# Rewrite of the masked prefix-sum and projection kernel as hand-synchronised engine programs with length-dependent loads

A Trainium2 kernel in Tile, reviewed for correctness before it was run.

## The reference

~~~python
import numpy as np
def setup_inputs():
    B, S, D = 8, 8192, 512
    return {
        "x": np.random.randn(B, S, D).astype(np.float32),
        "lengths": np.random.randint(16, S, size=(B,)).astype(np.int64),
        "w": np.random.randn(D, D).astype(np.float32),
    }
def reference(x, lengths, w):
    B, S, D = x.shape
    pos = np.arange(S)[None, :, None]
    mask = (pos < lengths[:, None, None]).astype(np.float32)
    masked = x * mask
    cs = np.cumsum(masked, axis=1)
    midpoints = (lengths // 2).clip(0)
    b_idx = np.arange(B)
    mid_features = cs[b_idx, midpoints, :]
    return np.matmul(mid_features[:, None, :], w).squeeze(1).astype(np.float32)
import numpy as _np_drawn
_drawn = setup_inputs
def setup_inputs():
    _np_drawn.random.seed(118111574)
    return _drawn()
~~~

## The kernel before

This version passed the check below.

~~~python
from contextlib import ExitStack
import concourse.bass as bass
import concourse.tile as tile
from concourse import bass_utils, mybir
from concourse._compat import with_exitstack
@with_exitstack
def kernel_body(
    ctx: ExitStack,
    tc: tile.TileContext,
    x: bass.AP,
    lengths: bass.AP,
    w: bass.AP,
    out: bass.AP,
):
    nc = tc.nc
    import concourse.bass as _b
    _b.log.warn_once_per_call_stack = lambda *a, **k: None
    ctx.enter_context(nc.allow_non_contiguous_dma(reason="meta"))
    B, S, D = x.shape
    assert D == 512 and B == 8
    SM = S // 2
    NCH = SM // 128
    G = 4
    NGRP = NCH // G
    f32 = mybir.dt.float32
    bf16 = mybir.dt.bfloat16
    f32r = mybir.dt.float32r
    i32 = mybir.dt.int32
    sb = ctx.enter_context(tc.tile_pool(name="sb", bufs=12))
    sc = ctx.enter_context(tc.tile_pool(name="sc", bufs=1))
    pp = ctx.enter_context(tc.tile_pool(name="pp", bufs=4, space=bass.MemoryType.PSUM))
    dp = ctx.enter_context(tc.tile_pool(name="dp", bufs=1, space=bass.MemoryType.DRAM))
    lens_i = sc.tile([1, 2 * B], i32)
    lsrc = lengths.tensor.reshape([B]).bitcast(i32).ap().rearrange("(o t) -> o t", o=1)
    nc.sync.dma_start(out=lens_i[:, :], in_=lsrc)
    mid_i = sc.tile([1, B], i32)
    nc.vector.tensor_scalar(out=mid_i[:], in0=lens_i[:, ::2], scalar1=1, scalar2=None,
                            op0=mybir.AluOpType.logical_shift_right)
    mid_f = sc.tile([1, B], f32)
    nc.vector.tensor_copy(out=mid_f[:], in_=mid_i[:])
    mid_bc = sc.tile([128, B], f32)
    nc.gpsimd.partition_broadcast(mid_bc[:], mid_f[:])
    iota_t = sc.tile([128, NCH], f32)
    nc.gpsimd.iota(iota_t[:], pattern=[[128, NCH]], base=0, channel_multiplier=1,
                   allow_small_or_imprecise_dtypes=True)
    mask_t = sc.tile([128, B, NCH], bf16)
    for b in range(B):
        nc.vector.tensor_scalar(out=mask_t[:, b, :], in0=iota_t[:],
                                scalar1=mid_bc[:, b:b + 1], scalar2=None,
                                op0=mybir.AluOpType.is_le)
    mf_sb = sc.tile([1, B, D], f32)
    xr = x.rearrange("b (ng g p) d -> b ng p g d", p=128, g=G)
    for b in range(B):
        ps = pp.tile([1, D], f32, tag="ps")
        for ng in range(NGRP):
            xt = sb.tile([128, G, D], f32, tag="xt")
            nc.sync.dma_start(out=xt[:], in_=xr[b, ng])
            xb = sb.tile([128, G, D], bf16, tag="xb")
            nc.vector.tensor_copy(out=xb[:], in_=xt[:])
            for g in range(G):
                c = ng * G + g
                nc.tensor.matmul(out=ps[:], lhsT=mask_t[:, b, c:c + 1], rhs=xb[:, g, :],
                                 start=(c == 0), stop=(c == NCH - 1))
        nc.vector.tensor_copy(out=mf_sb[:, b, :], in_=ps[:])
    mf_dram = dp.tile([1, B, D], f32)
    nc.sync.dma_start(out=mf_dram[:], in_=mf_sb[:])
    mf_t = sc.tile([128, 4, B], f32)
    for b in range(B):
        nc.sync.dma_start(out=mf_t[:, :, b],
                          in_=mf_dram[:, b, :].rearrange("o (kc p) -> (o p) kc", p=128))
    ps_out = pp.tile([B, D], f32)
    for kc in range(4):
        wt = sb.tile([128, D], f32)
        nc.sync.dma_start(out=wt[:], in_=w[kc * 128:(kc + 1) * 128, :])
        nc.tensor.matmul(out=ps_out[:], lhsT=mf_t[:, kc, :], rhs=wt[:],
                         start=(kc == 0), stop=(kc == 3))
    out_sb = sc.tile([B, D], f32)
    nc.vector.tensor_copy(out=out_sb[:], in_=ps_out[:])
    nc.sync.dma_start(out=out[:], in_=out_sb[:])
_INS = ['x', 'lengths', 'w']
_OUTS = [((8, 512), 'float32')]
def kernel(**inputs):
    import numpy as _np
    import concourse.bacc as _bacc
    import concourse.tile as _tile
    from concourse import mybir as _mybir
    from concourse.bass_utils import run_bass_kernel_spmd as _run
    nc = _bacc.Bacc("TRN2", target_bir_lowering=False, num_devices=1)
    arrays, args = {}, []
    for name in _INS:
        a = _np.ascontiguousarray(inputs[name])
        if a.dtype.kind in "iu":
            a = a.astype(_np.int64)
        arrays[f"in_{name}_dram"] = a
        args.append(nc.dram_tensor(f"in_{name}_dram", a.shape, _mybir.dt.from_np(a.dtype), kind="ExternalInput").ap())
    for i, (shape, dtype) in enumerate(_OUTS):
        dt = _mybir.dt.from_np(_np.dtype(dtype))
        args.append(nc.dram_tensor(f"out_{i}_dram", shape, dt, kind="ExternalOutput").ap())
    with _tile.TileContext(nc) as tc:
        kernel_body(tc, *args)
    r = _run(nc, [arrays], core_ids=[0])
    got = tuple(r.results[0][f"out_{i}_dram"] for i in range(len(_OUTS)))
    return got[0]
~~~

## The change

The kernel reads the rows each batch needs, `n = min(length // 2 + 1, length)` rows, split into whole 512-row blocks plus remainders of 256, 128 and up to 127 rows, the last rounded up to a multiple of 32. Each engine runs its own program inside one critical section, with explicit semaphores and register-driven branches. The row sums go through fp32 matmuls in four column tiles of the tensor engine, accumulating in one PSUM bank. Fold matmuls then add and transpose the four partial sums, and column-tiled matmuls apply `w`.

~~~diff
--- before.py
+++ after.py
@@ -1,9 +1,14 @@
 from contextlib import ExitStack
 import concourse.bass as bass
 import concourse.tile as tile
-from concourse import bass_utils, mybir
+from concourse import mybir
 from concourse._compat import with_exitstack
+F32 = mybir.dt.float32
+I32 = mybir.dt.int32
+ALU = mybir.AluOpType
+ds = bass.ds
+P = 128
 @with_exitstack
 def kernel_body(
     ctx: ExitStack,
     tc: tile.TileContext,
@@ -12,72 +17,197 @@
     w: bass.AP,
     out: bass.AP,
 ):
     nc = tc.nc
-    import concourse.bass as _b
-    _b.log.warn_once_per_call_stack = lambda *a, **k: None
-    ctx.enter_context(nc.allow_non_contiguous_dma(reason="meta"))
+    ctx.enter_context(nc.allow_non_contiguous_dma(reason="lengths"))
     B, S, D = x.shape
-    assert D == 512 and B == 8
-    SM = S // 2
-    NCH = SM // 128
     G = 4
-    NGRP = NCH // G
-    f32 = mybir.dt.float32
-    bf16 = mybir.dt.bfloat16
-    f32r = mybir.dt.float32r
-    i32 = mybir.dt.int32
-    sb = ctx.enter_context(tc.tile_pool(name="sb", bufs=12))
-    sc = ctx.enter_context(tc.tile_pool(name="sc", bufs=1))
-    pp = ctx.enter_context(tc.tile_pool(name="pp", bufs=4, space=bass.MemoryType.PSUM))
-    dp = ctx.enter_context(tc.tile_pool(name="dp", bufs=1, space=bass.MemoryType.DRAM))
-    lens_i = sc.tile([1, 2 * B], i32)
-    lsrc = lengths.tensor.reshape([B]).bitcast(i32).ap().rearrange("(o t) -> o t", o=1)
-    nc.sync.dma_start(out=lens_i[:, :], in_=lsrc)
-    mid_i = sc.tile([1, B], i32)
-    nc.vector.tensor_scalar(out=mid_i[:], in0=lens_i[:, ::2], scalar1=1, scalar2=None,
-                            op0=mybir.AluOpType.logical_shift_right)
-    mid_f = sc.tile([1, B], f32)
-    nc.vector.tensor_copy(out=mid_f[:], in_=mid_i[:])
-    mid_bc = sc.tile([128, B], f32)
-    nc.gpsimd.partition_broadcast(mid_bc[:], mid_f[:])
-    iota_t = sc.tile([128, NCH], f32)
-    nc.gpsimd.iota(iota_t[:], pattern=[[128, NCH]], base=0, channel_multiplier=1,
-                   allow_small_or_imprecise_dtypes=True)
-    mask_t = sc.tile([128, B, NCH], bf16)
-    for b in range(B):
-        nc.vector.tensor_scalar(out=mask_t[:, b, :], in0=iota_t[:],
-                                scalar1=mid_bc[:, b:b + 1], scalar2=None,
-                                op0=mybir.AluOpType.is_le)
-    mf_sb = sc.tile([1, B, D], f32)
-    xr = x.rearrange("b (ng g p) d -> b ng p g d", p=128, g=G)
-    for b in range(B):
-        ps = pp.tile([1, D], f32, tag="ps")
-        for ng in range(NGRP):
-            xt = sb.tile([128, G, D], f32, tag="xt")
-            nc.sync.dma_start(out=xt[:], in_=xr[b, ng])
-            xb = sb.tile([128, G, D], bf16, tag="xb")
-            nc.vector.tensor_copy(out=xb[:], in_=xt[:])
-            for g in range(G):
-                c = ng * G + g
-                nc.tensor.matmul(out=ps[:], lhsT=mask_t[:, b, c:c + 1], rhs=xb[:, g, :],
-                                 start=(c == 0), stop=(c == NCH - 1))
-        nc.vector.tensor_copy(out=mf_sb[:, b, :], in_=ps[:])
-    mf_dram = dp.tile([1, B, D], f32)
-    nc.sync.dma_start(out=mf_dram[:], in_=mf_sb[:])
-    mf_t = sc.tile([128, 4, B], f32)
-    for b in range(B):
-        nc.sync.dma_start(out=mf_t[:, :, b],
-                          in_=mf_dram[:, b, :].rearrange("o (kc p) -> (o p) kc", p=128))
-    ps_out = pp.tile([B, D], f32)
-    for kc in range(4):
-        wt = sb.tile([128, D], f32)
-        nc.sync.dma_start(out=wt[:], in_=w[kc * 128:(kc + 1) * 128, :])
-        nc.tensor.matmul(out=ps_out[:], lhsT=mf_t[:, kc, :], rhs=wt[:],
-                         start=(kc == 0), stop=(kc == 3))
-    out_sb = sc.tile([B, D], f32)
-    nc.vector.tensor_copy(out=out_sb[:], in_=ps_out[:])
-    nc.sync.dma_start(out=out[:], in_=out_sb[:])
+    BLK = P * G
+    NB = S // 2 // BLK
+    KC = D // P
+    STEP = 32
+    xf = x.rearrange("b s d -> (b s) d")
+    lens_words = lengths.tensor.reshape([B]).bitcast(I32).ap().rearrange("(o t) -> o t", o=1)
+    ctx.enter_context(tc.tile_critical(no_gpsimd_drain=True))
+    def sb(name, shape, dt=F32):
+        return ctx.enter_context(nc.sbuf_tensor(name, shape, dt))
+    def ps(name, shape):
+        return ctx.enter_context(nc.psum_tensor(name, shape, F32))
+    def sem(name):
+        return tc.alloc_semaphore(name)
+    xt = sb("xt", [P, 2, NB, G, D])
+    rem = sb("rem", [P, B, G, D])
+    wt = sb("wt", [P, KC, D])
+    lens = sb("lens", [P, 2 * B], I32)
+    cnt = sb("cnt", [P, B], I32)
+    cap = sb("cap", [P, B], I32)
+    row = sb("row", [P, 1], I32)
+    mask = sb("mask", [P, B, B])
+    sel = sb("sel", [P, 2 * B - 1])
+    zero = sb("zero", [1, D])
+    fold_i = sb("fold_i", [P, B], I32)
+    fold = sb("fold", [P, B])
+    s_sb = sb("s_sb", [P, D])
+    mf_sb = sb("mf_sb", [P, KC, B])
+    o_sb = sb("o_sb", [P, P])
+    s_ps = ps("s_ps", [P, D])
+    mf_ps = ps("mf_ps", [P, D])
+    o_ps = ps("o_ps", [P, D])
+    s_full = [[sem(f"full{b}_{k}") for k in range(NB)] for b in range(B)]
+    s_rem = [[sem(f"rem{b}_{k}") for k in range(3)] for b in range(B)]
+    s_free = [sem(f"free{b}") for b in range(B)]
+    s_w, s_len, s_out = sem("w"), sem("len"), sem("out")
+    s_pool, s_dve, s_dve2, s_pe = sem("pool"), sem("dve"), sem("dve2"), sem("pe")
+    def counts(eng):
+        regs = [eng.alloc_register(f"n_{eng.engine.name}_{i}") for i in range(2 * B)]
+        eng.load(regs, lens_words)
+        for b in range(B):
+            length, n = regs[2 * b], regs[2 * b + 1]
+            eng.reg_alu(n, length, 1, ALU.logical_shift_right)
+            eng.reg_alu(n, n, 1, ALU.add)
+            eng.reg_alu(n, n, length, ALU.min)
+        return regs[1::2], regs[0]
+    def whole_blocks(eng, n, body, k=0):
+        if k < NB:
+            with eng.If_cmp(n, BLK * (k + 1), "IS_GE"):
+                body(k)
+                whole_blocks(eng, n, body, k + 1)
+    block = ctx.enter_context(nc.Block(no_gpsimd_drain=True))
+    @block.sync
+    def _(sp):
+        ns, t = counts(sp)
+        for b in range(B):
+            def load_block(k):
+                if b >= 2:
+                    with sp.If_cmp(ns[b - 2], BLK * (k + 1), "IS_GE"):
+                        sp.wait_ge(s_free[b - 2], k + 1)
+                sp.dma_start(
+                    out=xt[:, b % 2, k],
+                    in_=x[b, k * BLK:(k + 1) * BLK].rearrange("(p g) d -> p g d", g=G),
+                ).then_inc(s_full[b][k], 16)
+            whole_blocks(sp, ns[b], load_block)
+        def rows(b, first, count):
+            return xf[ds(sp.snap(first) + b * S, count)]
+        sp.wait_ge(s_pool, 1)
+        for b in range(B):
+            base = sp.alloc_register(f"base{b}")
+            sp.reg_alu(t, ns[b], 256, ALU.bitwise_and)
+            with sp.If_cmp(t, 1, "IS_GE"):
+                sp.reg_alu(base, ns[b], ~(2 * 256 - 1), ALU.bitwise_and)
+                sp.dma_start(
+                    out=rem[:, b, 0:2],
+                    in_=rows(b, base, 256).rearrange("(p g) d -> p g d", g=2),
+                ).then_inc(s_rem[b][0], 16)
+            sp.reg_alu(t, ns[b], 128, ALU.bitwise_and)
+            with sp.If_cmp(t, 1, "IS_GE"):
+                sp.reg_alu(base, ns[b], ~(2 * 128 - 1), ALU.bitwise_and)
+                sp.dma_start(out=rem[:, b, 2], in_=rows(b, base, 128)).then_inc(s_rem[b][1], 16)
+            sp.reg_alu(t, ns[b], 127, ALU.bitwise_and)
+            sp.reg_alu(base, ns[b], ~127, ALU.bitwise_and)
+            def load_last(lo, hi):
+                if hi - lo == STEP:
+                    sp.dma_start(out=rem[:hi, b, 3], in_=rows(b, base, hi)).then_inc(s_rem[b][2], 16)
+                    return
+                mid = (lo + hi) // 2
+                with sp.If_cmp(t, mid, "IS_GT"):
+                    load_last(mid, hi)
+                with sp.Else():
+                    load_last(lo, mid)
+            with sp.If_cmp(t, 1, "IS_GE"):
+                load_last(0, 128)
+        sp.wait_ge(s_dve, 4)
+        for j in range(0, 4, 2):
+            sp.dma_start(out=out[:, j * P:(j + 1) * P], in_=o_sb[32 * j:32 * j + B]).then_inc(s_out, 16)
+        sp.wait_ge(s_out, 64)
+    @block.scalar
+    def _(act):
+        act.dma_start(out=lens[:], in_=lens_words.to_broadcast((P, 2 * B))).then_inc(s_len, 16)
+        act.dma_start(out=wt[:], in_=w.rearrange("(kc p) d -> p kc d", p=P)).then_inc(s_w, 16)
+        act.wait_ge(s_dve, 4)
+        for j in range(1, 4, 2):
+            act.dma_start(out=out[:, j * P:(j + 1) * P], in_=o_sb[32 * j:32 * j + B]).then_inc(s_out, 16)
+    @block.gpsimd
+    def _(pool):
+        pool.memset(rem[:, :, 3], 0.0).then_inc(s_pool, 1)
+        pool.iota(row[:], pattern=[[0, 1]], base=0, channel_multiplier=1)
+        pool.iota(fold_i[:], pattern=[[-1, B]], base=128, channel_multiplier=1).then_inc(s_pool, 1)
+    @block.vector
+    def _(dve):
+        dve.memset(sel[:], 0.0)
+        dve.memset(zero[:], 0.0)
+        dve.memset(mask[:], 0.0)
+        dve.memset(sel[:, B - 1:B], 1.0).then_inc(s_dve, 1)
+        dve.wait_ge(s_len, 16)
+        dve.tensor_scalar(out=cnt[:], in0=lens[:, ::2], scalar1=1, scalar2=None,
+                          op0=ALU.logical_shift_right)
+        dve.tensor_scalar(out=cap[:], in0=cnt[:], scalar1=1, scalar2=None, op0=ALU.add)
+        dve.tensor_tensor(out=cnt[:], in0=cap[:], in1=lens[:, ::2], op=ALU.min)
+        dve.tensor_scalar(out=cap[:], in0=cnt[:], scalar1=127, scalar2=None, op0=ALU.bitwise_and)
+        dve.wait_ge(s_pool, 2)
+        dve.tensor_tensor(out=mask[:].rearrange("p a b -> p (a b)")[:, ::B + 1], in0=cap[:],
+                          in1=row[:].to_broadcast((P, B)), op=ALU.is_gt)
+        dve.tensor_scalar(out=cnt[:], in0=fold_i[:], scalar1=31, scalar2=None, op0=ALU.bitwise_and)
+        dve.tensor_scalar(out=fold[:], in0=cnt[:], scalar1=0, scalar2=None,
+                          op0=ALU.is_equal).then_inc(s_dve, 1)
+        dve.wait_ge(s_pe, 1)
+        dve.tensor_copy(out=s_sb[:], in_=s_ps[:]).then_inc(s_dve, 1)
+        dve.wait_ge(s_pe, 2)
+        dve.tensor_copy(out=mf_sb[:].rearrange("p a b -> p (a b)"), in_=mf_ps[:, :KC * B]).then_inc(s_dve2, 1)
+        dve.wait_ge(s_pe, 3)
+        dve.tensor_copy(out=o_sb[:], in_=o_ps[:, :P]).then_inc(s_dve, 1)
+    @block.tensor
+    def _(pe):
+        ns, t = counts(pe)
+        def add(j, weights, rows):
+            return pe.matmul(s_ps[32 * j:32 * j + weights.shape[-1]], lhsT=weights, rhs=rows,
+                             start=False, stop=False, skip_group_check=True,
+                             tile_position=(0, 32 * j))
+        pe.wait_ge(s_dve, 1)
+        for j in range(4):
+            pe.matmul(s_ps[32 * j:32 * j + 32], lhsT=zero[:, :32], rhs=zero[:],
+                      start=True, stop=False, skip_group_check=True, tile_position=(0, 32 * j))
+        for b in range(B):
+            one = sel[:, B - 1 - b:2 * B - 1 - b]
+            def add_block(k):
+                pe.wait_ge(s_full[b][k], 16)
+                for j in range(G):
+                    mm = add(j, one, xt[:, b % 2, k, j])
+                mm.then_inc(s_free[b], 1)
+            whole_blocks(pe, ns[b], add_block)
+        pe.wait_ge(s_dve, 2)
+        for b in range(B):
+            one = sel[:, B - 1 - b:2 * B - 1 - b]
+            pe.reg_alu(t, ns[b], 256, ALU.bitwise_and)
+            with pe.If_cmp(t, 1, "IS_GE"):
+                pe.wait_ge(s_rem[b][0], 16)
+                for j in range(2):
+                    add(j, one, rem[:, b, j])
+            pe.reg_alu(t, ns[b], 128, ALU.bitwise_and)
+            with pe.If_cmp(t, 1, "IS_GE"):
+                pe.wait_ge(s_rem[b][1], 16)
+                add(2, one, rem[:, b, 2])
+            pe.reg_alu(t, ns[b], 127, ALU.bitwise_and)
+            with pe.If_cmp(t, 1, "IS_GE"):
+                pe.wait_ge(s_rem[b][2], 16)
+                add(3, mask[:, b], rem[:, b, 3])
+        for j in range(4):
+            mm = pe.matmul(s_ps[32 * j:32 * j + 32], lhsT=zero[:, :32], rhs=zero[:],
+                           start=False, stop=True, skip_group_check=True,
+                           tile_position=(0, 32 * j))
+        mm.then_inc(s_pe, 1)
+        pe.wait_ge(s_dve, 3)
+        for kc in range(KC):
+            mm = pe.matmul(mf_ps[:, kc * B:(kc + 1) * B], lhsT=s_sb[:, kc * P:(kc + 1) * P],
+                           rhs=fold[:], start=True, stop=True)
+        mm.then_inc(s_pe, 1)
+        pe.wait_ge(s_dve2, 1)
+        pe.wait_ge(s_w, 16)
+        for kc in range(KC):
+            for j in range(4):
+                mm = pe.matmul(o_ps[32 * j:32 * j + B, :P], lhsT=mf_sb[:, kc],
+                               rhs=wt[:, kc, j * P:(j + 1) * P],
+                               start=(kc == 0), stop=(kc == KC - 1), tile_position=(0, 32 * j))
+        mm.then_inc(s_pe, 1)
 _INS = ['x', 'lengths', 'w']
 _OUTS = [((8, 512), 'float32')]
 def kernel(**inputs):
     import numpy as _np
~~~

## The check

The check is the build for the chip, then a run in the instruction-level simulator with its race detector on. The run must end, and the outputs must be finite and agree with the reference within bounds. The ways it can end:

A. it passes
B. a data race: two accesses to the same memory (SBUF, PSUM or DRAM) that nothing orders, a PSUM bank conflict among them
C. a semaphore race: a wait that different increments can meet, or an increment or clear that is not ordered with a wait and can change what the wait sees
D. deadlock or hang: instructions wait on each other for ever, whether the build finds the cycle, the simulator stops, or the run times out
E. NaN or inf turns up in an output or on the way
F. wrong values: finite, but they differ from the reference by more than the check allows
G. a read of memory that was never written or still holds another tile's data, or an access out of bounds
H. the build refuses the kernel: no space, an operand or instruction that the hardware rules do not allow, or a check of the builder such as low-precision accumulation
I. the chip stops the program with an error

## The review, before the run

**Row arithmetic.** `n` lies in 9..4096. Whole blocks cover `n & ~511`. The 256 piece starts at `n & ~511`, the 128 piece at `n & ~255` and the last piece at `n & ~127`, so the pieces tile exactly. `load_last` picks 32, 64, 96 or 128 rows, always at least `n & 127`. `mask` is `cap > row` on the diagonal `[:, ::B + 1]`. Rows not loaded are zero from `pool.memset(rem[:, :, 3], 0.0)`, and `sp.wait_ge(s_pool, 1)` orders that memset before the DMA. Safe.

**Space.** `xt` 128 KiB, `rem` 64 KiB, `wt` 8 KiB and about 5.2 KiB of small tensors come to roughly 205 KiB per partition. The Trainium skill's SBUF page gives about 208 KiB usable. PSUM uses three banks. The kernel allocates 64+24+8+7 = 103 semaphores.

**Semaphores.** `s_full` and `s_rem` have one DMA each, and SP and PE take the same branches from the same lengths. `s_dve` gets four increments, all from DVE: sel, fold, s_sb, o_sb. The waits for 1 to 4 match. `s_pe` reaches 3 and `s_pool` 2. `s_out` gets four DMAs of 16, and the only wait is for 64. No cycle: for its loads SP waits only on PE work for earlier batches and on `s_pool`, which GpSimd raises without waiting.

**`xt` reuse.** Slot `(b % 2, k)` is guarded by `sp.wait_ge(s_free[b - 2], k + 1)`, only if batch b-2 used block k.
- If b-2 has at least one block, the wait at k=0 shows that PE has passed all of b-4, so later k are covered.
- If b-2 has none (length below 1022, about 12%), only the b-1 load's wait on b-3 protects b-4's slot.
- With b-3 or b-1 also empty, and b-4 and b non-empty, nothing orders the overwrite. That is about 6% of random length sets.

**`s_ps`.** Zero matmuls with `start=True` cover all 32 partitions of each quadrant, so every later `start=False` adds onto a defined value. The Trainium skill's PSUM page puts the clear at bank × written quadrants, so the four starts do not disturb each other. DVE reads only after `s_pe` reaches 1.

**`mf_ps` and `o_ps`.** `mf_ps` columns are single-matmul groups. `o_ps` interleaves four groups, each in its own quadrant, so `start=(kc == 0)` clears only its own. PE and DVE never share a bank unordered.

**Unwritten PSUM.** The `o_ps` matmuls write partitions 32j..32j+7, yet `tensor_copy(out=o_sb[:], in_=o_ps[:, :P])` copies all 128. The other 96 partitions hold NaN fill. They belong to `o_sb` rows that no output DMA reads (`o_sb[32 * j:32 * j + B]`). A per-instruction NaN check would still object.

**DVE chain.** `cnt` → `cap` → `cnt` → `cap` → `mask`, and `cnt` → `fold`, run with no wait on a DVE semaphore between dependent operations. The Trainium skill's VectorE page reports stale same-engine reads on silicon without a semaphore. If the race detector orders one engine's instructions by program order, this passes. If it models the pipeline, it is a race. This place deserves the least trust.

**Layouts and numerics.** `sel[:, B-1-b:2*B-1-b]` puts the one in column b. `fold` is one where p mod 32 equals b, with base 128 keeping the masked value positive. `mf_sb[:, kc]` matches `wt`'s `(kc p)` split. All matmuls are fp32, tighter than the earlier bf16 path.

**Build.** Less certain builder points are the negative immediates in `reg_alu` and `ds` on an unbounded snapped value. Neither contradicts a stated rule.

Semaphore counts, indices and accumulation all close. The open points depend on checker strictness or unlucky lengths.

A 0.49, B 0.25, C 0.03, D 0.02, E 0.08, F 0.03, G 0.05, H 0.04, I 0.01

Forecast: A.

## The result

The version failed with a data race.

~~~text
RaceCondition: Single-core race (core 0)
WRITE(sel) without proper synchronization with prior op WRITE(sel) which is DVE instruction #1, but this WRITE is only synchronized with DVE instructions through #0.
Prior Instruction I-1048 : DVE Memset out=[dt.float32@sel_set:[[15, 128], [1, 15]]] mode=Const constant=0 
Current Instruction I-1051 : DVE Memset out=[dt.float32@sel_set+7:[[15, 128], [1, 1]]] mode=Const constant=1065353216  update:S[dve]++1
~~~

## The repair

A later version passed the same check. Against the failing version:

~~~diff
--- before.py
+++ after.py
@@ -56,7 +56,7 @@
     s_rem = [[sem(f"rem{b}_{k}") for k in range(3)] for b in range(B)]
     s_free = [sem(f"free{b}") for b in range(B)]
     s_w, s_len, s_out = sem("w"), sem("len"), sem("out")
-    s_pool, s_dve, s_dve2, s_pe = sem("pool"), sem("dve"), sem("dve2"), sem("pe")
+    s_pool, s_dve, s_pe = sem("pool"), sem("dve"), sem("pe")
     def counts(eng):
         regs = [eng.alloc_register(f"n_{eng.engine.name}_{i}") for i in range(2 * B)]
         eng.load(regs, lens_words)
@@ -71,6 +71,7 @@
             with eng.If_cmp(n, BLK * (k + 1), "IS_GE"):
                 body(k)
                 whole_blocks(eng, n, body, k + 1)
+    DVE_SEL, DVE_MASK = 3, 12
     block = ctx.enter_context(nc.Block(no_gpsimd_drain=True))
     @block.sync
     def _(sp):
@@ -114,7 +115,7 @@
                     load_last(lo, mid)
             with sp.If_cmp(t, 1, "IS_GE"):
                 load_last(0, 128)
-        sp.wait_ge(s_dve, 4)
+        sp.wait_ge(s_dve, DVE_MASK + 3)
         for j in range(0, 4, 2):
             sp.dma_start(out=out[:, j * P:(j + 1) * P], in_=o_sb[32 * j:32 * j + B]).then_inc(s_out, 16)
         sp.wait_ge(s_out, 64)
@@ -122,7 +123,7 @@
     def _(act):
         act.dma_start(out=lens[:], in_=lens_words.to_broadcast((P, 2 * B))).then_inc(s_len, 16)
         act.dma_start(out=wt[:], in_=w.rearrange("(kc p) d -> p kc d", p=P)).then_inc(s_w, 16)
-        act.wait_ge(s_dve, 4)
+        act.wait_ge(s_dve, DVE_MASK + 3)
         for j in range(1, 4, 2):
             act.dma_start(out=out[:, j * P:(j + 1) * P], in_=o_sb[32 * j:32 * j + B]).then_inc(s_out, 16)
     @block.gpsimd
@@ -132,28 +133,39 @@
         pool.iota(fold_i[:], pattern=[[-1, B]], base=128, channel_multiplier=1).then_inc(s_pool, 1)
     @block.vector
     def _(dve):
-        dve.memset(sel[:], 0.0)
-        dve.memset(zero[:], 0.0)
-        dve.memset(mask[:], 0.0)
-        dve.memset(sel[:, B - 1:B], 1.0).then_inc(s_dve, 1)
+        done = 0
+        def step(do, *args, **kw):
+            nonlocal done
+            if done:
+                dve.wait_ge(s_dve, done)
+            do(*args, **kw).then_inc(s_dve, 1)
+            done += 1
+        step(dve.memset, zero[:], 0.0)
+        step(dve.memset, sel[:], 0.0)
+        step(dve.memset, sel[:, B - 1:B], 1.0)
+        assert done == DVE_SEL
+        step(dve.memset, mask[:], 0.0)
+        step(dve.memset, o_ps[:, :P], 0.0)
         dve.wait_ge(s_len, 16)
-        dve.tensor_scalar(out=cnt[:], in0=lens[:, ::2], scalar1=1, scalar2=None,
-                          op0=ALU.logical_shift_right)
-        dve.tensor_scalar(out=cap[:], in0=cnt[:], scalar1=1, scalar2=None, op0=ALU.add)
-        dve.tensor_tensor(out=cnt[:], in0=cap[:], in1=lens[:, ::2], op=ALU.min)
-        dve.tensor_scalar(out=cap[:], in0=cnt[:], scalar1=127, scalar2=None, op0=ALU.bitwise_and)
+        step(dve.tensor_scalar, out=cnt[:], in0=lens[:, ::2], scalar1=1, scalar2=None,
+             op0=ALU.logical_shift_right)
+        step(dve.tensor_scalar, out=cap[:], in0=cnt[:], scalar1=1, scalar2=None, op0=ALU.add)
+        step(dve.tensor_tensor, out=cnt[:], in0=cap[:], in1=lens[:, ::2], op=ALU.min)
+        step(dve.tensor_scalar, out=cap[:], in0=cnt[:], scalar1=127, scalar2=None,
+             op0=ALU.bitwise_and)
         dve.wait_ge(s_pool, 2)
-        dve.tensor_tensor(out=mask[:].rearrange("p a b -> p (a b)")[:, ::B + 1], in0=cap[:],
-                          in1=row[:].to_broadcast((P, B)), op=ALU.is_gt)
-        dve.tensor_scalar(out=cnt[:], in0=fold_i[:], scalar1=31, scalar2=None, op0=ALU.bitwise_and)
-        dve.tensor_scalar(out=fold[:], in0=cnt[:], scalar1=0, scalar2=None,
-                          op0=ALU.is_equal).then_inc(s_dve, 1)
+        step(dve.tensor_tensor, out=mask[:].rearrange("p a b -> p (a b)")[:, ::B + 1], in0=cap[:],
+             in1=row[:].to_broadcast((P, B)), op=ALU.is_gt)
+        step(dve.tensor_scalar, out=cnt[:], in0=fold_i[:], scalar1=31, scalar2=None,
+             op0=ALU.bitwise_and)
+        step(dve.tensor_scalar, out=fold[:], in0=cnt[:], scalar1=0, scalar2=None, op0=ALU.is_equal)
+        assert done == DVE_MASK
         dve.wait_ge(s_pe, 1)
-        dve.tensor_copy(out=s_sb[:], in_=s_ps[:]).then_inc(s_dve, 1)
+        step(dve.tensor_copy, out=s_sb[:], in_=s_ps[:])
         dve.wait_ge(s_pe, 2)
-        dve.tensor_copy(out=mf_sb[:].rearrange("p a b -> p (a b)"), in_=mf_ps[:, :KC * B]).then_inc(s_dve2, 1)
+        step(dve.tensor_copy, out=mf_sb[:].rearrange("p a b -> p (a b)"), in_=mf_ps[:, :KC * B])
         dve.wait_ge(s_pe, 3)
-        dve.tensor_copy(out=o_sb[:], in_=o_ps[:, :P]).then_inc(s_dve, 1)
+        step(dve.tensor_copy, out=o_sb[:], in_=o_ps[:, :P])
     @block.tensor
     def _(pe):
         ns, t = counts(pe)
@@ -161,7 +173,7 @@
             return pe.matmul(s_ps[32 * j:32 * j + weights.shape[-1]], lhsT=weights, rhs=rows,
                              start=False, stop=False, skip_group_check=True,
                              tile_position=(0, 32 * j))
-        pe.wait_ge(s_dve, 1)
+        pe.wait_ge(s_dve, DVE_SEL)
         for j in range(4):
             pe.matmul(s_ps[32 * j:32 * j + 32], lhsT=zero[:, :32], rhs=zero[:],
                       start=True, stop=False, skip_group_check=True, tile_position=(0, 32 * j))
@@ -173,7 +185,7 @@
                     mm = add(j, one, xt[:, b % 2, k, j])
                 mm.then_inc(s_free[b], 1)
             whole_blocks(pe, ns[b], add_block)
-        pe.wait_ge(s_dve, 2)
+        pe.wait_ge(s_dve, DVE_MASK)
         for b in range(B):
             one = sel[:, B - 1 - b:2 * B - 1 - b]
             pe.reg_alu(t, ns[b], 256, ALU.bitwise_and)
@@ -194,12 +206,12 @@
                            start=False, stop=True, skip_group_check=True,
                            tile_position=(0, 32 * j))
         mm.then_inc(s_pe, 1)
-        pe.wait_ge(s_dve, 3)
+        pe.wait_ge(s_dve, DVE_MASK + 1)
         for kc in range(KC):
             mm = pe.matmul(mf_ps[:, kc * B:(kc + 1) * B], lhsT=s_sb[:, kc * P:(kc + 1) * P],
                            rhs=fold[:], start=True, stop=True)
         mm.then_inc(s_pe, 1)
-        pe.wait_ge(s_dve2, 1)
+        pe.wait_ge(s_dve, DVE_MASK + 2)
         pe.wait_ge(s_w, 16)
         for kc in range(KC):
             for j in range(4):
~~~

## Which parts matter

Each of these was run through the same check:

- only the part of the repair at lines 74 to 117 (from `block = ctx.enter_context(nc.Block(no_gpsimd_drain=True))`) of the failing version: failed with a data race, as before
- the repair without its part at lines 59 to 59 (from `s_pool, s_dve, s_dve2, s_pe = sem("pool"), sem("dve"), sem("dve2"), se`) of the failing version: passed the check
- the repair without its part at lines 125 to 125 (from `act.wait_ge(s_dve, 4)`) of the failing version: read memory that it had not written, or went out of bounds ("RuntimeError: Attempt to read data for sbuf tensor o_sb (id: 20) accessed memory that's uninitialized")
- the repair without its part at lines 176 to 176 (from `pe.wait_ge(s_dve, 2)`) of the failing version: failed with a data race ("RaceCondition: Single-core race (core 0) / READ(mask) without proper synchronization with prior op WRITE(mask) which is DVE instruction #4, but this READ is only synchronized with DVE instructions through #3. / Prior Instruction I-1054 : DVE Memset wait:S[dve]>=3 out=[dt.float32@mask_set:[[64, 128], [1, 64]]] mode=Const constant=0  update:S[dve]++1")

## Why

**The fault.** The change enters `tc.tile_critical(no_gpsimd_drain=True)` and writes each engine's program by hand, so ordering between engines, and between dependent vector-engine instructions, has to be put in by hand, as a wait or an explicit drain. The vector program starts with four memsets:

- `dve.memset(sel[:], 0.0)`
- `dve.memset(zero[:], 0.0)`
- `dve.memset(mask[:], 0.0)`
- `dve.memset(sel[:, B - 1:B], 1.0).then_inc(s_dve, 1)`

The fourth writes column 7 of `sel`, which the first also writes. The tool's ids agree: I-1048 is the whole-tile memset and I-1051, three later, is `sel_set+7` with constant 1065353216 (1.0 in fp32).

Only the fourth memset increments a semaphore, and no DVE wait precedes it. The detector therefore holds that it is "only synchronized with DVE instructions through #0", meaning none, while the earlier write is DVE instruction #1. Program order on the vector engine does not count as ordering here.

The same pattern runs on below. `cnt` → `cap` → `cnt` → `cap` → `mask` and `cnt` → `fold` are dependent instructions with no wait on a DVE semaphore between them. The run stopped at the first pair, so the later pairs were not reported.

**What removes it.** The helper `step` issues `dve.wait_ge(s_dve, done)` before each DVE instruction after the first, and gives each one an increment. Each instruction then starts only after its predecessor has completed. This is real ordering, not a silenced check.

The count is: `zero` 1, `sel` 2, `sel` column 3 (`DVE_SEL`), `mask` 4, `o_ps` 5, four length operations 6 to 9, mask diagonal 10, the `bitwise_and` with 31 at 11, and `fold` 12 (`DVE_MASK`). Then come `s_sb` 13, `mf_sb` 14 and `o_sb` 15.

**Lines that follow from it.** More increments on `s_dve` make the old thresholds too early, so the consumers must be renumbered.

- Without the change to `act.wait_ge(s_dve, 4)`, the wait is met after the mask memset. The output DMA then reads `o_sb` uninitialised, as that run reports.
- Without the change to `pe.wait_ge(s_dve, 2)`, the tensor engine reads `mask` ordered only after DVE instruction #3, while its memset is #4.

Neither old threshold caused the original failure. They matched the old count of four increments. The other renumbered waits were not dropped one at a time in the runs shown.

**Lines that have nothing to do with it.** Without the removal of `s_dve2` from line 59 the kernel still passes. The part at lines 74 to 117, taken alone, leaves the vector program as it was and fails as before; it does not remove the race, but it defines `DVE_SEL` and `DVE_MASK` and renumbers SP's wait, which the full repair uses. Putting `zero` before `sel` does not matter to the ordering.

**What stays open.**

- `step(dve.memset, o_ps[:, :P], 0.0)` fills the 96 PSUM partitions that the output matmuls never write but `tensor_copy(out=o_sb[:], in_=o_ps[:, :P])` reads. That read could have been a further failure, but no run isolates it.
- Waits only at the dependent pairs might have been enough. Not run.
- The repair leaves the `s_free` guard on `xt` untouched and passes with the lengths of the fixed seed. Other lengths were not run.

## On a chip

The Trainium skill's VectorE page measures stale data on trn2 when consecutive dependent DVE instructions have no semaphore between them, so the adjacent `cnt`/`cap` operations could give a wrong mask there. The reported pair, two writes of `sel` with two memsets between them, is not a case it measures; the page says one intervening operation removed the staleness in its read cases. Nothing shown was run on a chip.

## The review in hindsight

The review named the right mechanism and then forecast A. It called the "DVE chain" the place of least trust and wrote: "If the race detector orders one engine's instructions by program order, this passes. If it models the pipeline, it is a race." It left that question open and put 0.49 on the lenient reading against 0.25 on B. It had just cited the page on stale same-engine reads, and the semaphore rules also say that waits on the same engine are often required. A detector built on semaphores would sensibly follow them.

The chain was also begun too late, at `cnt`. The `sel` memset and the one-column memset three lines below it overlap, and they come before it. The review checked where the one lands in `sel`, not the order of its two writes.

The semaphore paragraph found that `s_dve` "gets four increments" and that the waits match. That shows the waits can be met. It does not show that the fourteen DVE instructions are ordered among themselves, and no DVE line in the failing version waits on `s_dve`.

The `xt` and PSUM concerns were fairly marked as open. They were not the first failure.

## What to carry to other kernels

When code moves from automatic synchronisation into a hand-synchronised section, list every pair of instructions on one engine that touch the same bytes, write after write included, and find the wait or explicit drain between them; among the pairs here, the matmuls accumulating into `s_ps` passed this check without one. Program order on the Vector engine is not accepted as that wait. When increments are added to a shared semaphore, renumber every consumer: in the runs above, a threshold left behind gave a second race in one place and an uninitialised read in another.
